# A change to a kernel

A Trainium2 kernel in Tile. Each change is traced through the code before it is run; then its result is given, and at the end why.

## The inputs

From the reference program:

~~~python
D_MODEL = 1024
BATCH = 1
SEQ = 512
DEPTH = 1
N_HEADS = 16
HEAD_DIM = 64
N_KV_GROUPS = 4
HEADS_PER_GROUP = N_HEADS // N_KV_GROUPS
CMP_BLOCK = 32
CMP_STRIDE = 16
CMP_HIDDEN = 256
SEL_BLOCK = 64
N_SELECT = 16
WINDOW = 512
NSA_Q_BLOCK = 64
FORCE = 1e4
CONV_DIM = D_MODEL
CONV_WIDTH = 3
N_MEM = 256
MEM_HEADS = 4
MEM_HEAD_DIM = D_MODEL // MEM_HEADS
REL_BUCKETS = 32
REL_MAX_DIST = 128
D_FF = 2816
EPS = 1e-6
NEG = -1e30
NSA_WIDTH = N_HEADS * HEAD_DIM
KV_WIDTH = N_KV_GROUPS * HEAD_DIM
MEM_WIDTH = MEM_HEADS * MEM_HEAD_DIM
IN_SPLITS = (NSA_WIDTH, 6 * KV_WIDTH, 3 * N_HEADS, 3 * CONV_DIM, MEM_WIDTH, 3 * D_MODEL)
IN_WIDTH = NSA_WIDTH + 6 * KV_WIDTH + 3 * N_HEADS + 3 * CONV_DIM + MEM_WIDTH + 3 * D_MODEL
CHUNK = 64
SWA_HEADS = 16
SWA_KV_HEADS = 2
SWA_HEAD_DIM = 64
SWA_GROUP = SWA_HEADS // SWA_KV_HEADS
SWA_WINDOW = 128
SWA_WIN_CHUNKS = SWA_WINDOW // CHUNK
SWA_BLOCK = 128
GLA_HEADS = 4
GLA_KEY_DIM = D_MODEL // 2
GLA_VAL_DIM = D_MODEL
def setup_inputs(seed=0):
    out = dict(first_inputs(seed))
    for name, value in second_inputs(seed + 1).items():
        if name != "x":
            out[name + "_2"] = value
    return out
def setup_inputs(seed=0):
    import zlib
    import numpy as np
    out = dict(_drawn_inputs(seed))
    spreads = {}
    factors = {'q_norm_g': 8.0,
     'k_norm_g': 8.0,
     'cmp_pe_k': 8.0,
     'cmp_pe_v': 4.072,
     'conv_b': 5.011,
     'mem_norm_g': 8.0,
     'mem_q_norm_g': 8.0,
     'mem_k_norm_g': 8.0,
     'ffn2_norm_g': 2.673,
     'norm_mix_w_2': 4.821,
     'b_gate_2': 8.0,
     'attn_sinks_2': 8.0,
     'gla_gate_b_2': 4.805,
     'gla_norm_w_2': 8.0,
     'norm_mem_q_w_2': 8.0,
     'norm_mem_kv_w_2': 8.0,
     'norm_ffn_w_2': 15.332,
     'norm_final_w_2': 8.06}
    for name, (base, spread) in spreads.items():
        noise = np.random.default_rng([zlib.crc32(name.encode()), seed]).standard_normal(out[name].shape)
        drawn = base * np.exp(spread * noise) if base else spread * noise
        out[name] = __import__('jax').numpy.asarray(drawn.astype(out[name].dtype))
    for name, factor in factors.items():
        out[name] = (out[name] * factor).astype(out[name].dtype)
    return out
~~~

## The kernel

This version passes the check below. Parts that the changes do not touch are left out, as marked.

~~~python
import math
from contextlib import ExitStack
import numpy as np
import concourse.bass as bass
from concourse import mybir
F32 = mybir.dt.float32
F32R = mybir.dt.float32r
I32 = mybir.dt.int32
AF = mybir.ActivationFunctionType
ALU = mybir.AluOpType
AX = mybir.AxisListType
P = 128
S = 512
D = 1024
KT = D // P
DFF = 2816
EPS = 1e-6
BIG = 1e30
NMEM = 256
WC = 1120
QK = 14
FGROUPS = ((0, 8), (8, 15), (15, 22))
LINE = 640
OFF = (0, 128, 384, 768)
OFF2 = (0, 128, 384, 640)
def _unit_t(w):
    k, n = w.shape
    return np.ascontiguousarray(
        w.reshape(k // P, P, n // P, P).transpose(2, 1, 0, 3).reshape(n // P, P, k)
    )
def _unit_m(w, ku):
    k, n = w.shape
    return np.ascontiguousarray(
        w.reshape(k // P // ku, ku, P, n).transpose(0, 2, 1, 3).reshape(k // P // ku, P, ku * n)
    )
def _col(v):
    return v.reshape(-1, P).T
def _bucket(n):
    large = 16 + (np.log(np.maximum(n, 1) / 16) / math.log(8) * 16).astype(np.int64)
    return np.where(n < 16, n, np.minimum(large, 31))
def _onehot(dist):
    m = np.zeros((33, dist.size), np.float32)
    ok = dist >= 0
    m[_bucket(np.maximum(dist, 0))[ok], np.nonzero(ok)[0]] = -1.0
    m[32, ~ok] = BIG
    return m
# ... lines 47 to 68 left out
    c["bm"] = bm.reshape(64, 4 * P)
    c["vmask"] = np.repeat((p[:, None] // 32 == np.arange(4)[None, :]).astype(np.float32), 64, axis=1)
    c["valid"] = (p[:, None] >= 31).astype(np.float32)
    same = (p[:, None] // 64) == (p[None, :] // 64)
    c["tri"] = (same & (p[:, None] > p[None, :])).astype(np.float32)
    c["chk"] = (p[:, None] // 64 == np.arange(2)[None, :]).astype(np.float32)
    qch = p[:, None] // 64
    kch = np.arange(256)[None, :] // 64 - 2
    c["swam"] = np.where((kch <= qch) & (kch >= qch - 2), 0.0, BIG).astype(np.float32)
    c["oh1"] = _onehot(511 - np.arange(LINE))
    b, e = np.meshgrid(np.arange(16), np.arange(64), indexing="ij")
    c["oh2"] = _onehot((-16 * (e - 31) + b - 31).reshape(-1))
    return {k: np.ascontiguousarray(v) for k, v in c.items()}
_COLS = (
    ("ffn1", 8), ("mix", 8), ("qn", 1), ("kn", 1), ("cw0", 8), ("cw1", 8), ("cw2", 8), ("cb", 8),
    ("memn", 8), ("mq", 2), ("mk", 2), ("ffn2", 8), ("mix2", 8), ("bg", 16), ("glan", 2),
    ("mq2", 8), ("mkv2", 8), ("ffn3", 8), ("fin", 8),
)
_OFF = {}
_n = 0
for _k, _w in _COLS:
    _OFF[_k] = _n
    _n += _w
NCOL = _n
def _arrays(i):
    i = {k: np.asarray(v) for k, v in i.items()}
    a = dict(("c_" + k, v) for k, v in _constants().items())
    a["xT"] = np.ascontiguousarray(i["x"][0].T.reshape(KT, P, S))
    for n, m in (("mem1", i["mem"]), ("mem2", i["mem_2"])):
        a[n] = np.ascontiguousarray(m[0].T.reshape(KT, P, NMEM).transpose(1, 0, 2).reshape(P, KT * NMEM))
    dup = lambda v: np.concatenate([v, v]).reshape(P, 1)
    cw = i["conv_w"][0]
    cols = dict(
        ffn1=_col(i["ffn1_norm_g"][0]), mix=_col(i["mix_norm_g"][0]), qn=dup(i["q_norm_g"][0]),
        kn=dup(i["k_norm_g"][0]), cw0=_col(cw[0]), cw1=_col(cw[1]), cw2=_col(cw[2]),
        cb=_col(i["conv_b"][0]), memn=_col(i["mem_norm_g"][0]), mq=_col(i["mem_q_norm_g"][0]),
        mk=_col(i["mem_k_norm_g"][0]), ffn2=_col(i["ffn2_norm_g"][0]), mix2=_col(i["norm_mix_w_2"][0]),
        bg=_col(i["b_gate_2"][0]), glan=_col(i["gla_norm_w_2"][0]), mq2=_col(i["norm_mem_q_w_2"][0]),
        mkv2=_col(i["norm_mem_kv_w_2"][0]), ffn3=_col(i["norm_ffn_w_2"][0]), fin=_col(i["norm_final_w_2"]),
    )
    a["cols"] = np.ascontiguousarray(np.concatenate([cols[k] for k, _ in _COLS], axis=1))
    pe = np.concatenate([np.concatenate([i["cmp_pe_k"][0].T] * 2), np.concatenate([i["cmp_pe_v"][0].T] * 2)], axis=1)
    a["pe"] = np.ascontiguousarray(pe)
    a["rel"] = np.ascontiguousarray(i["rel_bias"])
    a["sinks"] = np.ascontiguousarray(i["attn_sinks_2"])
    def ffn(n, wa, wb, wo):
        wab = np.stack([_unit_t(wa), _unit_t(wb)], axis=1)
        a[n + "_ab"] = wab.reshape(-1, P, D)
        for gi, (k0, k1) in enumerate(FGROUPS):
            a[f"{n}_o{gi}"] = _unit_t(wo[k0 * P:k1 * P])
    for n, wi, wo in (("f1", "ffn1_w_in", "ffn1_w_out"), ("f2", "ffn2_w_in", "ffn2_w_out")):
        w = i[wi][0]
        ffn(n, w[:, :DFF], w[:, DFF:], i[wo][0])
    ffn("f3", i["w_ffn_gate_2"][0], i["w_ffn_up_2"][0], i["w_ffn_down_2"][0])
    w = i["w_in"][0]
    a["m1_q"] = np.concatenate([_unit_t(np.concatenate([
        w[:, 256 * g:256 * (g + 1)], w[:, 1536 + 64 * g:1600 + 64 * g], w[:, 2048 + 64 * g:2112 + 64 * g]], axis=1))
        for g in range(4)])
    a["m1_c"] = _unit_t(w[:, 1024:1536])
    a["m1_v"] = np.concatenate([
        _unit_m(np.concatenate([w[:, 1792 + 128 * h:1920 + 128 * h], w[:, 2304 + 128 * h:2432 + 128 * h],
                                w[:, 2560 + 24 * h:2584 + 24 * h]], axis=1), 4) for h in range(2)])
    t = [_unit_t(w[:, 2608 + D * j:2608 + D * (j + 1)]) for j in range(7)]
    a["m1_f"] = np.ascontiguousarray(np.stack([t[4], t[0], t[1], t[2], t[5]], axis=1).reshape(-1, P, D))
    a["m1_qm"] = t[3]
    a["m1_gm"] = t[6]
    wm = i["w_mem_kv"][0]
    a["m1_km"] = _unit_t(wm[:, :D])
    a["m1_vm"] = np.concatenate([_unit_m(wm[:, D + 512 * h:D + 512 * (h + 1)], 2) for h in range(2)])
    a["m1_o"] = _unit_t(i["w_out"][0])
    a["cw1"] = np.concatenate([_unit_m(i["cmp_w1_k"][0], 4), _unit_m(i["cmp_w1_v"][0], 4)])
    w2k = i["cmp_w2_k"][0]
    a["cw2k"] = _unit_m(np.concatenate([w2k, w2k], axis=1), 2)
    a["cw2v"] = _unit_m(i["cmp_w2_v"][0], 2)
    w = i["w_in_2"][0]
    qa, ka, va, qg, kg, vg, gg, alr, gt = np.split(
        w, np.cumsum([1024, 128, 128, 512, 512, 1024, 1024, 16]).tolist(), axis=1)
    t0 = np.concatenate([alr, va, kg[:, :256], vg[:, :512]], axis=1)
    t1 = np.concatenate([kg[:, 256:], vg[:, 512:]], axis=1)
    a["m2_t0"] = np.concatenate([_unit_m(t0[:, 456 * j:456 * (j + 1)], 2) for j in range(2)])
    a["m2_t1"] = np.concatenate([_unit_m(t1[:, 384 * j:384 * (j + 1)], 2) for j in range(2)])
    a["m2_qg"] = _unit_t(qg)
    a["m2_gg"] = _unit_t(gg)
    a["m2_qa"] = _unit_t(qa)
    a["m2_ka"] = _unit_t(ka)
    a["m2_o"] = np.ascontiguousarray(np.stack(
        [_unit_t(gt[:, :D]), _unit_t(gt[:, D:]), _unit_t(i["w_attn_o_2"][0]), _unit_t(i["w_gla_o_2"][0])],
        axis=1).reshape(-1, P, D))
    a["m2_mo"] = _unit_t(i["w_mix_o_2"][0])
    gw = np.zeros((33, 512), np.float32)
    gw[:16] = i["gla_gate_w2_2"][0]
    gw[32] = i["gla_gate_b_2"][0]
    a["glw"] = gw
    a["x2_q"] = _unit_t(i["w_mem_q_2"][0])
    wm = i["w_mem_kv_2"][0]
    a["x2_k"] = _unit_t(wm[:, :256])
    a["x2_v"] = _unit_m(wm[:, 256:], 4)
    a["x2_o"] = np.ascontiguousarray(_unit_t(i["w_mem_o_2"][0]).reshape(2, 4, P, 256).transpose(0, 2, 1, 3)).reshape(2, P, D)
    return a
class _Net:
    def __init__(self, nc, tc, a, out, dbg=None):
        self.nc, self.tc, self.a, self.out, self.dbg = nc, tc, a, out, dbg or {}
        self.n = 0
    def name(self, s):
        self.n += 1
        return f"{s}{self.n}"
    def t(self, pool, shape, dt, tag, bufs=None):
        return pool.tile(shape, dt, tag=tag, name=self.name(tag), bufs=bufs)
    def pool(self, name, side=None):
        return self.tc.tile_pool(name=name, bufs=1, side=side, reuse_waits="tile")
    def ps(self, tag, shape=(P, S)):
        return self.t(self.pp, list(shape), F32, tag, self.PSB[tag])
    def psf(self, shape=(P, S)):
        self.pi = (self.pi + 1) % 7
        return self.ps("gsgtgst"[self.pi], shape)
    def mm(self, o, l, r, first, last):
        self.pm = self.nc.tensor.matmul(o, l, r, start=first, stop=last)
    def mm3(self, o, lh, ll, rh, rl, first, last):
        self.mm(o, lh, rh, first, False)
        self.mm(o, lh, rl, False, False)
        self.mm(o, ll, rh, False, last)
    def tr(self, o, i):
        self.nc.tensor.transpose(o, i, self.ident)
    def tt(self, o, x, y, op, e=None):
        (e or self.nc.vector).tensor_tensor(o, x, y, op=op)
    def mul(self, o, x, y, e=None):
        self.tt(o, x, y, ALU.mult, e)
    def ts(self, o, x, s1, op0, s2=None, op1=None):
        if op1 is None:
            self.nc.vector.tensor_scalar(o, x, s1, None, op0=op0)
        else:
            self.nc.vector.tensor_scalar(o, x, s1, s2, op0=op0, op1=op1)
    def stt(self, o, x, s, y, op0, op1):
        self.nc.vector.scalar_tensor_tensor(o, x, s, y, op0=op0, op1=op1)
    def act(self, o, x, f, **k):
        return self.nc.scalar.activation(o, x, f, **k)
    def copy(self, o, x):
        self.nc.scalar.copy(o, x)
    def split(self, h, l, x):
        self.copy(h, x)
        self.tt(l, x, h.bitcast(F32), ALU.subtract)
    def dump(self, key, ap):
        if key in self.dbg:
            self.nc.sync.dma_start(self.dbg[key], ap)
    def cc(self, key, j=0):
        o = _OFF[key] + j
        return self.cols[:, o:o + 1]
    def w(self, arr, u, n, split=False):
        nc = self.nc
        if (arr, u) in self.pre:
            return self.pre.pop((arr, u))
        self.wi += 1
        wp, wc, nb = self.wps[self.wi % len(self.wps)]
        raw = self.t(wp, [P, wc], F32, "wr", nb)
        h = self.t(wp, [P, wc], F32R, "wh", nb)
        l = self.t(wp, [P, wc], F32R, "wl", nb)
        def load(s, e):
            nc.sync.dma_start(raw[:, s], self.a[arr][u][:, s])
            self.copy(h[:, s], raw[:, s])
            self.tt(l[:, s], raw[:, s], h[:, s].bitcast(F32), ALU.subtract, e)
        e = self.wes[self.wi % len(self.wes)]
        if split:
            return [lambda: load(slice(0, n // 2), e), lambda: load(slice(n // 2, n), nc.gpsimd), h, l]
        load(slice(0, n), e)
        return h, l
    def chunk(self, ps, arr, u, mh, ml, nk=KT):
        h, l = self.w(arr, u, nk * P)
        for k in range(nk):
            c = slice(k * P, (k + 1) * P)
            self.mm3(ps, h[:, c], l[:, c], mh[k], ml[k], k == 0, k == nk - 1)
            if k == self.half and self.mid:
                mid, self.mid = self.mid, None
                mid()
    def moving(self, arr, u0, n, ku, ah, al, nt, tags, evac):
        ps = [self.ps(tags[i], (P, n)) if tags else self.psf((P, n)) for i in range(nt)]
        nu = KT // ku
        for u in range(nu):
            h, l = self.w(arr, u0 + u, ku * n)
            for i in range(nt):
                ti = slice(i * P, i * P + P)
                for kk in range(ku):
                    k = ku * u + kk
                    c = slice(kk * n, kk * n + n)
                    self.mm(ps[i], ah[k][:, ti], h[:, c], k == 0, False)
                    self.mm(ps[i], al[k][:, ti], h[:, c], False, False)
                    self.mm(ps[i], ah[k][:, ti], l[:, c], False, k == KT - 1)
                if u == nu - 1:
                    evac(i, ps[i])
    def rsqrt(self, pool, v, shape, tag):
        y = self.t(pool, shape, F32, tag + "y", 1)
        t = self.t(pool, shape, F32, tag + "t", 1)
        self.ts(t.bitcast(I32), v.bitcast(I32), 1, ALU.logical_shift_right)
        self.ts(y.bitcast(I32), t.bitcast(I32), -1.0, ALU.mult, float(0x5F3759DF), ALU.add)
        for _ in range(3):
            self.mul(t, v, y)
            self.stt(t, t, -0.5, y, ALU.mult, ALU.mult)
            self.stt(y, t, 1.5, y, ALU.add, ALU.mult)
        return y
    def row_rms(self, acc, nt, tag, bufs):
        g = self.g
        ps = self.ps("t", (P, 8))
        for i in range(nt):
            self.mm(ps[:, 2 * i:2 * i + 2], acc[:, i * P:(i + 1) * P], self.ones, True, True)
        v = self.t(g, [P, 8], F32, "rsv", 2)
        self.ts(v[:, :2 * nt], ps[:, :2 * nt], 1.0 / D, ALU.mult, EPS, ALU.add)
        y = self.rsqrt(g, v[:, :2 * nt], [P, 2 * nt], "rs" + str(nt))
        rc = self.t(g, [P, nt], F32, tag + "c", bufs)
        self.nc.vector.tensor_copy(rc, y.rearrange("p (a b) -> p a b", b=2)[:, :, 0])
        rh = self.t(g, [P, nt], F32R, "rsh", 2)
        rl = self.t(g, [P, nt], F32R, "rsl", 2)
        self.split(rh, rl, rc)
        return rc, rh, rl
    def row_cast(self, rh, rl, nt, tag, bufs):
        g = self.g
        pb = self.ps("t", (P, nt * P))
        for i in range(nt):
            o = pb[:, i * P:(i + 1) * P]
            self.mm(o, rh[:, i:i + 1].to_broadcast([P, P]), self.identr, True, False)
            self.mm(o, rl[:, i:i + 1].to_broadcast([P, P]), self.identr, False, True)
        rb = self.t(g, [P, nt * P], F32, tag + "b", bufs)
        self.copy(rb, pb)
        return rb
    def begin_norm(self, key=None):
        self.nk = key
        self.acc = self.t(self.g, [P, S], F32, "acc", 1)
        self.xh, self.xl = [], []
    def norm_sq(self, j, e=None):
        x = self.X[j]
        sq = self.t(self.g, [P, S], F32, "sq", 2) if j else self.acc
        if e and j < 6:
            self.mul(sq, x, x, e)
        else:
            self.act(sq, x, AF.Square)
        if j:
            self.tt(self.acc, self.acc, sq, ALU.add, e)
    def norm_x(self, j):
        if self.nk:
            h = self.t(self.g, [P, S], F32R, "xs", 16)
            l = self.t(self.g, [P, S], F32R, "xs", 16)
            gc = self.cc(self.nk, j)
            self.last = self.nc.scalar.activation(h, self.X[j], AF.Copy, scale=gc)
            self.stt(l, self.X[j], gc, h.bitcast(F32), ALU.mult, ALU.subtract)
            self.xh.append(h)
            self.xl.append(l)
    def end_norm(self):
        self._r = self._rb = None
    @property
    def rc(self):
        if self._r is None:
            self._r = self.row_rms(self.acc, 4, "r", 1)
        return self._r[0]
    @property
    def rb(self):
        if self._rb is None:
            self.rc
            self._rb = self.row_cast(*self._r[1:], 4, "r", 1)
        return self._rb
    def spill(self, j):
        self.nc.sync.dma_start(self.xd[j], self.X[j])
    def reload(self):
        self.X = [self.t(self.g, [P, S], F32, "x", 8) for _ in range(KT)]
        for j in range(KT):
            self.nc.sync.dma_start(self.X[j], self.xd[j])
    def setup(self):
        nc, a, g = self.nc, self.a, self.g
        self.X = [self.t(g, [P, S], F32, "x", 8) for _ in range(KT)]
        self.cols = self.t(g, [P, NCOL], F32, "cols", 1)
        nc.gpsimd.dma_start(self.cols, a["cols"])
        warm = self.t(g, [P, S], F32, "sq", 2)
        nc.vector.memset(warm, 0.0)
        ps = self.ps("o")
        for _ in range(2):
            self.mm(ps, warm[:, :P], warm, True, True)
        self.act(warm[:, 0:2], warm[:, 0:2], AF.Copy)
        ws = [self.w("f1_ab", u, D, split=True) for u in range(2)]
        for j in range(KT):
            nc.sync.dma_start(self.X[j], a["xT"][j])
            if j < 4:
                ws[j % 2][j // 2]()
        for u in range(2):
            self.pre["f1_ab", u] = ws[u][2:]
        def load(key, pool=g):
            src = a["c_" + key]
            t = self.t(pool, list(src.shape), F32, key, 1)
            nc.sync.dma_start(t, src)
            return t
        self.ident = load("ident")
        self.ones = load("ones")
        self.identr = self.t(g, [P, P], F32R, "identr", 1)
        nc.vector.tensor_copy(self.identr, self.ident)
        self.ind = load("ind")
        self.im = load("im")
        self.valid = load("valid")
        self.load = load
        self.qs = self.t(g, [P, 3], F32, "qs", 1)
        self.ts(self.qs[:, 0:1], self.cc("qn"), -0.125, ALU.mult)
        o = _OFF["mq"]
        self.ts(self.qs[:, 1:3], self.cols[:, o:o + 2], -1.0 / 16, ALU.mult)
        o = _OFF["bg"]
        self.bg5 = self.t(g, [P, 16], F32, "bg5", 1)
        self.ts(self.bg5, self.cols[:, o:o + 16], 0.5, ALU.mult)
    def tables(self, p):
        nc, a = self.nc, self.a
        box = {}
        def line(key, width, n):
            def go():
                if "rel" not in box:
                    box["rel"] = self.t(p, [33, 16], F32, "rel", 1)
                    nc.vector.memset(box["rel"], 1.0)
                    nc.gpsimd.dma_start(box["rel"][0:32], a["rel"])
                oh = self.load(key, pool=p)
                box[key] = self.t(p, [16, 2 * width], F32, key + "l", 1)
                for j in range(2):
                    ps = self.ps("t", (16, width))
                    s = slice(width * j, width * (j + 1))
                    self.mm(ps, box["rel"], oh[:, s], True, True)
                    nc.vector.tensor_copy(box[key][:, s], ps)
            return go
        def rows(j):
            def go():
                s = slice(2 * j, 2 * j + 2)
                nc.gpsimd.dma_start(self.dline[s], self.drel[s, None, :].to_broadcast([2, P, LINE]))
            return go
        def cmpline():
            nc.gpsimd.dma_start(self.drel, box["oh1"])
            nc.gpsimd.dma_start(self.dcmp, box["oh2"])
        def cmprows(i, k):
            def go():
                dc = self.dcmp
                nc.gpsimd.dma_start(
                    self.dtabc[16 * k:16 * k + 16, i].rearrange("b (h c) -> b h c", c=32),
                    bass.AP(tensor=dc.tensor, offset=dc.offset + 31 - k - 8 * i, ap=[[64, 16], [1024, 16], [1, 32]]))
            return go
        st = [line("oh1", LINE // 2, 2), line("oh2", 512, 2), cmpline]
        st += [rows(j) for j in range(8)]
        st += [cmprows(i, k) for i in range(4) for k in range(8)]
        return st
    def tick(self, n=1):
        for _ in range(n):
            if self.todo:
                self.todo.pop(0)()
    def ffn(self, key, scale, hook, lag=1):
        nc = self.nc
        with self.pool(key) as p:
            self.wps = [self.wps[0], (p, D, 2)]
            for gi, (k0, k1) in enumerate(FGROUPS):
                uh, ul = [], []
                wait = []
                for c in range(k0, k1):
                    pa, pb = self.psf(), self.psf()
                    if c == 0:
                        ws = [self.w(key + "_ab", u, D) for u in range(2)]
                        for k in range(KT):
                            s = slice(k * P, (k + 1) * P)
                            for ps, (h, l) in zip((pa, pb), ws):
                                self.mm3(ps, h[:, s], l[:, s], self.xh[k], self.xl[k], k == 0, k == KT - 1)
                    else:
                        self.chunk(pa, key + "_ab", 2 * c, self.xh, self.xl)
                        if c == lag:
                            with self.tc.issue_after(self.pm.ins):
                                self.rb
                        self.chunk(pb, key + "_ab", 2 * c + 1, self.xh, self.xl)
                    if c == lag - 1:
                        with self.tc.issue_after(self.pm.ins):
                            self.rc
                    wait.append((pa, pb))
                    if c < lag:
                        continue
                    for pa, pb in wait:
                        z = self.t(p, [P, S], F32, "z", 3)
                        self.mul(z, pa, self.rb)
                        self.act(z, z, AF.Silu)
                        self.mul(z, z, self.rb)
                        u = self.t(p, [P, S], F32, "u", 2)
                        self.mul(u, z, pb)
                        h = self.t(p, [P, S], F32R, "uh", 8)
                        l = self.t(p, [P, S], F32R, "ul", 8)
                        self.split(h, l, u)
                        uh.append(h)
                        ul.append(l)
                        self.tick()
                    wait = []
                last = gi == len(FGROUPS) - 1
                for n in range(KT):
                    po = self.psf()
                    self.chunk(po, f"{key}_o{gi}", n, uh, ul, k1 - k0)
                    self.stt(self.X[n], po, scale, self.X[n], ALU.mult, ALU.add)
                    self.tick()
                    if last:
                        hook(n)
            self.tick(len(self.todo))
            self.wps = self.wps[:1]
    def stack(self, qh_tile, x, e):
        o, r = slice(64 * e, 64 * e + 64), slice(64 - 64 * e, 128 - 64 * e)
        self.copy(qh_tile[o], x[o])
        self.tt(qh_tile[r], x[o], qh_tile[o].bitcast(F32), ALU.subtract)
    def kstack(self, kh, kl, x, e):
        o, r = slice(64 * e, 64 * e + 64), slice(64 - 64 * e, 128 - 64 * e)
        self.copy(kh[o], x[o])
        self.copy(kh[r], x[o])
        self.tt(kl[o], x[o], kh[o].bitcast(F32), ALU.subtract)
        self.tt(kl[r], x[o], kh[o].bitcast(F32), ALU.subtract)
    def halves(self, p, o, po, e):
        own, oth = slice(64 * e, 64 * e + 64), slice(64 - 64 * e, 128 - 64 * e)
        t = self.t(p, [P, S], F32, "half", 1)
        self.copy(t[own], po[oth])
        self.tt(o[own], po[own], t[own], ALU.add)
    def gate(self, p, arr, u, bias=None, tag="tg", bufs=2):
        pg = self.ps("g")
        self.chunk(pg, arr, u, self.xh, self.xl)
        z = self.t(p, [P, S], F32, tag, bufs)
        self.mul(z, pg, self.rb)
        if bias is None:
            self.act(z, z, AF.Tanh, scale=0.5)
        else:
            self.act(z, z, AF.Tanh, scale=0.5, bias=bias)
        return z
    def mem_prep(self, p, keep, key, gain, box):
        acc = self.t(p, [P, NMEM], F32, "macc", 1)
        box["h"], box["l"] = [], []
        def step(k):
            def go():
                raw = self.t(p, [P, NMEM], F32, "mraw", 2)
                self.nc.sync.dma_start(raw, self.a[key][:, k * NMEM:(k + 1) * NMEM])
                sq = acc if k == 0 else self.t(p, [P, NMEM], F32, "msq", 2)
                self.act(sq, raw, AF.Square)
                if k:
                    self.tt(acc, acc, sq, ALU.add)
                h = self.t(keep, [P, NMEM], F32R, "mh", KT)
                l = self.t(keep, [P, NMEM], F32R, "ml", KT)
                gc = self.cc(gain, k)
                self.act(h, raw, AF.Copy, scale=gc)
                self.stt(l, raw, gc, h.bitcast(F32), ALU.mult, ALU.subtract)
                box["h"].append(h)
                box["l"].append(l)
            return go
        def rms():
            box["rc"], *box["r"] = self.row_rms(acc, 2, "rm", 1)
        def cast():
            box["rb"] = self.row_cast(*box["r"], 2, "rm", 1)
        return [step(k) for k in range(KT)] + [rms, cast]
    def mem_kv(self, p):
        nc, bm, im = self.nc, self.bm, self.im
        with self.pool("memr") as q:
            mh, ml, mrc, mrb = (self.mem[k] for k in ("h", "l", "rc", "rb"))
            kr = []
            for c in range(KT):
                ps = self.ps("g", (P, NMEM))
                self.chunk(ps, "m1_km", c, mh, ml)
                k = self.t(q, [P, NMEM], F32, "kr", KT)
                self.mul(k, ps, mrb)
                kr.append(k)
            with self.tc.issue_after(self.pm.ins):
                self.rb
            vh = [self.t(p, [P, D], F32R, f"vmh{i}", 1) for i in range(2)]
            vl = [self.t(p, [P, D], F32R, f"vml{i}", 1) for i in range(2)]
            for hf in range(2):
                pv = [self.ps("g") for _ in range(2)]
                for u in range(4):
                    h, l = self.w("m1_vm", 4 * hf + u, 1024)
                    for i in range(2):
                        for kk in range(2):
                            k = 2 * u + kk
                            c = slice(kk * S, kk * S + S)
                            ti = slice(i * P, i * P + P)
                            f, e = k == 0, k == KT - 1
                            self.mm(pv[i], mh[k][:, ti], h[:, c], f, False)
                            self.mm(pv[i], ml[k][:, ti], h[:, c], False, False)
                            self.mm(pv[i], mh[k][:, ti], l[:, c], False, e)
                for i in range(2):
                    t = self.t(self.g, [P, S], F32, "sq", 2)
                    self.ts(t, pv[i], mrc[:, i:i + 1], ALU.mult)
                    s = slice(hf * S, hf * S + S)
                    self.split(vh[i][:, s], vl[i][:, s], t)
            st = self.ps("t", (4, NMEM))
            for c in range(KT):
                sq = self.t(q, [P, NMEM], F32, "ksq", 2)
                self.act(sq, kr[c], AF.Square)
                self.mm(st, im[:, 4 * (c // 2):4 * (c // 2) + 4], sq, c == 0, c == 7)
            r = self.head_scale(q, st, NMEM, 4)
            kh, kl = [], []
            for c in range(KT):
                ps = self.ps("t", (P, NMEM))
                self.mm(ps, bm[:, (c // 2) * P:(c // 2 + 1) * P], r, True, True)
                self.stt(kr[c], ps, self.cc("mk", c % 2), kr[c], ALU.mult, ALU.mult)
                h = self.t(p, [P, NMEM], F32R, "kmh", KT)
                l = self.t(p, [P, NMEM], F32R, "kml", KT)
                self.split(h, l, kr[c])
                kh.append(h)
                kl.append(l)
        return kh, kl, vh, vl
    def head_scale(self, p, st, n, rows):
        v = self.t(p, [rows, n], F32, f"hv{n}", 1)
        self.ts(v, st, EPS, ALU.add)
        y = self.rsqrt(p, v, [rows, n], f"hn{n}")
        r = self.t(p, [64, n], F32R, f"hr{n}", 1)
        self.nc.vector.memset(r.bitcast(F32), 0.0)
        self.copy(r[0:rows], y)
        self.tt(r[32:32 + rows], y, r[0:rows].bitcast(F32), ALU.subtract)
        return r
    def mem_q(self, c0, c1):
        qr = []
        for c in range(c0, c1):
            ps = self.ps("g")
            self.chunk(ps, "m1_qm", c, self.xh, self.xl)
            t = self.t(self.g, [P, S], F32, "x", 8)
            self.mul(t, ps, self.rb)
            qr.append(t)
        return qr
    def mem_heads(self, qr, kh, kl, vh, vl):
        bm = self.bm
        with self.pool("memh") as q:
            st = self.ps("t", (4, S))
            for c in range(KT):
                sq = self.t(self.g, [P, S], F32, "sq", 2)
                self.act(sq, qr[c], AF.Square)
                self.mm(st, self.im[:, 4 * (c // 2):4 * (c // 2) + 4], sq, c == 0, c == 7)
            r = self.head_scale(q, st, S, 4)
            for h in range(4):
                tg = [self.gate(q, "m1_gm", 2 * h + d, bufs=2) for d in range(2)]
                qh, ql = [], []
                for d in range(2):
                    ps = self.ps("t")
                    self.mm(ps, bm[:, h * P:(h + 1) * P], r, True, True)
                    x = qr[2 * h + d]
                    self.stt(x, ps, self.qs[:, 1 + d:2 + d], x, ALU.mult, ALU.mult)
                    a = self.t(q, [P, S], F32R, "qh", 4)
                    b = self.t(q, [P, S], F32R, "ql", 4)
                    self.split(a, b, x)
                    qh.append(a)
                    ql.append(b)
                pt = self.softmax_mem(q, [(qh[d], ql[d], kh[2 * h + d], kl[2 * h + d]) for d in range(2)], 3)
                pt = self.turn_mem(q, pt)
                for d in range(2):
                    po = self.ps("o")
                    c = slice((2 * h + d) * P, (2 * h + d + 1) * P)
                    for m in range(2):
                        self.mm3(po, vh[m][:, c], vl[m][:, c], pt[m][0], pt[m][1], m == 0, m == 1)
                    t = self.t(self.g, [P, S], F32, "x", 8)
                    self.stt(t, tg[d], 1.0, po, ALU.add, ALU.mult)
                    self.M.append(t)
    def softmax_mem(self, q, parts, np_, on_act=()):
        pr = self.t(q, [P, 4, NMEM], F32, "pm", 3)
        nm = self.t(q, [P, 4], F32, "nm", 2)
        sm = self.t(q, [P, 4], F32, "sm", 2)
        for i in range(4):
            ps = self.ps("s", (P, NMEM))
            ti = slice(i * P, i * P + P)
            seq = []
            for part in parts:
                if np_ == 3:
                    qh, ql, kh, kl = part
                    seq += [(qh, kh), (qh, kl), (ql, kh)]
                else:
                    qs, kh, kl = part
                    seq += [(qs, kh), (qs, kl)]
            for n, (x, y) in enumerate(seq):
                self.mm(ps, x[:, ti], y, n == 0, n == len(seq) - 1)
            self.nc.vector.tensor_reduce(nm[:, i:i + 1], ps, op=ALU.min, axis=AX.X)
            self.act(pr[:, i], ps, AF.Exp, scale=-1.0, bias=nm[:, i:i + 1], accum_out=sm[:, i:i + 1])
        rs = self.t(q, [P, 4], F32, "rsm", 2)
        self.nc.vector.reciprocal(rs, sm)
        for i in range(4):
            if i in on_act:
                self.act(pr[:, i], pr[:, i], AF.Copy, scale=rs[:, i:i + 1])
# ... lines 634 to 636 left out
    def turn_mem(self, q, pr):
        out = []
        for m in range(2):
            pt = self.ps("t")
            for i in range(4):
                self.tr(pt[:, i * P:(i + 1) * P], pr[:, i, m * P:(m + 1) * P])
            h = self.t(q, [P, S], F32R, f"pmh{m}", 1)
            l = self.t(q, [P, S], F32R, f"pml{m}", 1)
            self.split(h, l, pt)
            out.append((h, l))
        return out
    def cmp_src(self, p, kv):
        src = []
        for c in range(2):
            ps = self.ps("g")
            self.chunk(ps, "m1_c", 2 * kv + c, self.xh, self.xl)
            t = self.t(p, [P, S], F32, "kcr", 4)
            self.mul(t, ps, self.rb)
            src.append(t.rearrange("p (i l) -> p l i", l=16))
        return src
# ... lines 657 to 717 left out
        ps = self.ps("t", (P, P))
# ... lines 719 to 747 left out
    def nsa_qk(self, p, g):
        box = {}
        for go in self.nsa_qk_steps(p, g, box):
            go()
        return box[g]
    def nsa_qk_steps(self, p, g, box):
        raw = []
        def go(c):
            ps = self.ps("g")
            self.chunk(ps, "m1_q", 3 * g + c, self.xh, self.xl)
            t = self.t(p, [P, S], F32, "qk", QK)
            self.mul(t, ps, self.rb)
            raw.append(t)
            if c == 2:
                box[g] = self.nsa_norm(p, raw)
        return [lambda: go(0), lambda: go(1), lambda: go(2)]
# ... lines 764 to 791 left out
    def nsa_v(self, p, hf):
        vt = self.t(p, [P, 4, 4, P], F32R, "vt", 1)
        gt = self.t(p, [P, 4, 24], F32, "gt", 2)
        def evac(i, ps):
            t = self.t(p, [P, 4, 64], F32, "vtmp", 1)
            self.ts(t, ps[:, :256].rearrange("p (a b) -> p a b", a=4), self.rc[:, i:i + 1], ALU.mult)
            self.split(vt[:, i, :, 0:64], vt[:, i, :, 64:128], t)
            self.act(gt[:, i], ps[:, 256:280], AF.Tanh, scale=self.rc5[:, i:i + 1])
            self.ts(gt[:, i], gt[:, i], 0.5, ALU.mult, 0.5, ALU.add)
        self.moving("m1_v", 2 * hf, 280, 4, self.xh, self.xl, 4, "gggt", evac)
        return vt, gt
# ... lines 803 to 806 left out
        ps = self.ps("s")
# ... lines 808 to 864 left out
    def nsa_turn(self, p, sp, js):
        n = sum(S - P * j for j in js)
        pt = self.ps("t", (P, n))
        c = 0
        for j in js:
            for i in range(j, 4):
                self.tr(pt[:, c:c + P], sp[:, OFF[i] + j * P:OFF[i] + (j + 1) * P])
                c += P
        ph = self.t(p, [P, n], F32R, f"pth{js[0]}", 1)
        pl = self.t(p, [P, n], F32R, f"ptl{js[0]}", 1)
        self.split(ph, pl, pt)
        return ph, pl
    def nsa_apply(self, po, vt, vi, js, parts, first, last):
        c = 0
        for j in js:
            w = S - P * j
            self.mm(po[:, j * P:], vt[:, j, vi], parts[0][:, c:c + w], first and j == 0, False)
            self.mm(po[:, j * P:], vt[:, j, vi], parts[1][:, c:c + w], False, last and j == js[-1])
            c += w
    def nsa_conv(self, p, c):
        nc = self.nc
        pr = []
        def go(j):
            ps = self.ps("g")
            self.chunk(ps, "m1_f", 5 * c + j, self.xh, self.xl)
            t = self.t(p, [P, S], F32, "cv", 4)
            self.mul(t, ps, self.rb)
            pr.append(t)
        def end():
            u, cg, b = pr
            self.mul(u, u, cg, nc.gpsimd)
            y = self.t(p, [P, S], F32, "cv", 4)
            self.ts(y, u, self.cc("cw2", c), ALU.mult, self.cc("cb", c), ALU.add)
            self.stt(y[:, 1:], u[:, :S - 1], self.cc("cw1", c), y[:, 1:], ALU.mult, ALU.add)
            self.stt(y[:, 2:], u[:, :S - 2], self.cc("cw0", c), y[:, 2:], ALU.mult, ALU.add)
            self.mul(b, b, y, nc.gpsimd)
            tg = self.gate(p, "m1_f", 5 * c + 4)
            self.stt(b, tg, 1.0, b, ALU.add, ALU.mult)
            self.tt(self.M[c], self.M[c], b, ALU.add, nc.gpsimd)
        return [lambda: go(3), lambda: go(2), lambda: go(1), end]
    def nsa_gate(self, p, c, o):
        tg = self.gate(p, "m1_f", 5 * c)
        self.stt(o, tg, 1.0, o, ALU.add, ALU.mult)
        self.tt(self.M[c], self.M[c], o, ALU.add, self.nc.gpsimd)
    def nsa(self, p):
# ... lines 910 to 912 left out
        for k in range(32):
# ... lines 914 to 917 left out
            if st == 0:
                o = self.t(p, [P, S], F32, "o", 2)
                fill = self.nsa_conv(p, c)
                if c % 2 and g < 3:
                    fill = self.nsa_qk_steps(p, g + 1, qk) + fill
                per = -(-len(fill) // 4)
# ... lines 924 to 927 left out
            def mid():
                turn.append(self.nsa_turn(p, sp, (0,)))
                turn.append(self.nsa_turn(p, sp, (1, 3)))
# ... lines 931 to 936 left out
            sc = iter((None, None))
            if k < 31 and k != 15:
                sc = self.nsa_scores(p, (k + 1) // 2, 1 - br, (*qk[(k + 1) // 8], vg[1]))
            turn.append(self.nsa_turn(p, sp, (2,)))
# ... lines 941 to 953 left out
            if k == 15:
                vg = self.nsa_v(p, 1)
            if k % 8 == 7 and k < 31:
                pc[g + 1] = self.nsa_cmp(p, g + 1, qk[g + 1][0], vg[1])
            if k == 15:
# ... lines 959 to 970 left out
            def between(c):
                def go(u):
                    if u < 3:
                        qr.extend(self.mem_q(c + u, c + u + 1))
                return go
# ... lines 976 to 980 left out
    def mix1(self):
        nc, g = self.nc, self.g
        self.M = []
        with self.pool("m1k") as kp:
# ... lines 985 to 994 left out
            self.rc5 = self.t(g, [P, 4], F32, "rc5", 1)
            self.ts(self.rc5, self.rc, 0.5, ALU.mult)
            with self.pool("att") as p:
                self.rn = self.t(p, [64, S], F32R, "rn", 1)
# ... lines 999 to 1016 left out
    def tok(self, arr, widths, tm):
        c0 = 0
        u = 0
        for n in widths:
            def evac(i, ps):
                self.act(tm[i][:, c0:c0 + n], ps, AF.Copy, scale=self.rc[:, i:i + 1])
            self.moving(arr, u, n, 2, self.xh, self.xl, 4, None, evac)
            u += 4
            c0 += n
    def gla(self, keep):
        nc = self.nc
        osum = self.t(keep, [P, 16], F32, "os", 1)
        with self.pool("gla") as p:
# ... lines 1030 to 1045 left out
            def gates(c):
                ps = self.ps("g")
                self.chunk(ps, "m2_gg", c, self.xh, self.xl)
                z = self.t(keep, [P, S], F32, "og", 16)
                self.mul(z, ps, self.rb)
                th = self.t(self.g, [P, S], F32, "sq", 2)
                self.act(th, z, AF.Tanh, scale=0.5)
                self.stt(z, th, 1.0, z, ALU.add, ALU.mult)
                sg.append(z)
            for pr in range(2):
# ... lines 1056 to 1059 left out
                for hh in range(2):
                    ps = self.ps("g")
                    self.chunk(ps, "m2_qg", 2 * pr + hh, self.xh, self.xl)
                    t = self.t(self.g, [P, S], F32, "sq", 2)
                    self.stt(t, ps, 128.0 ** -0.5, self.rb, ALU.mult, ALU.mult)
                    h = self.t(p, [P, S], F32R, "qgh", 2)
                    l = self.t(p, [P, S], F32R, "qgl", 2)
# ... lines 1067 to 1168 left out
    def swa(self, keep, ogh, ogl):
        nc = self.nc
        oah, oal = [], []
        with self.pool("swa") as p:
# ... lines 1173 to 1180 left out
            t = self.t(self.g, [P, S], F32, "sq", 2)
            self.mul(t, ps, self.rb)
            kst = []
            for e in range(2):
# ... lines 1185 to 1189 left out
            def queries(c):
                ps = self.ps("g")
                self.chunk(ps, "m2_qa", c, self.xh, self.xl)
                t = self.t(p, [P, S], F32, "qr", 2)
                self.stt(t, ps, -0.125, self.rb, ALU.mult, ALU.mult)
                for e in range(2):
                    q = self.t(p, [P, S], F32R, "q", 3)
                    self.stack(q, t, e)
                    qst[2 * c + e] = q
            def scores(h):
                return self.swa_scores(p, h, qst.pop(h), kst[h // 8], swam, sk, nsk) if h < 16 else iter((0, 0))
            queries(0)
            *_, sp = scores(0)
            for h in range(16):
# ... lines 1204 to 1209 left out
                def mid():
                    for js in ((0, 2), (1, 3)):
                        turn.append(self.swa_turn(p, sp, js))
                self.mid = mid
                self.half = 5
                if e == 0 and c < 7:
                    queries(c + 1)
                if e:
                    mid, self.mid = self.mid, None
                    gb = self.gate(self.g, "m2_o", 4 * c + 1, self.bg5[:, 8 + c:9 + c], "sq", 2)
                    self.half, self.mid = 2, mid
                    pb = self.ps("g")
                    self.chunk(pb, "m2_o", 4 * c + 3, ogh, ogl)
                if self.mid:
                    self.mid = None
# ... lines 1225 to 1231 left out
                if e:
                    m = self.t(self.g, [P, S], F32, "x", 8)
                    self.stt(m, gb, 1.0, pb, ALU.add, ALU.mult)
                    self.M.append(m)
                    hh = self.t(keep, [P, S], F32R, "oah", 8)
# ... lines 1237 to 1282 left out
    def swa_apply(self, po, va, js, parts):
        c = 0
        for j in js:
            w = 256 if j < 3 else 128
            dst = po[:, j * P:j * P + w]
            self.mm(dst, va[j], parts[0][:, c:c + w], j == 0, False)
            self.mm(dst, va[j], parts[1][:, c:c + w], False, j == 3)
            c += w
# ... lines 1291 to 1310 left out
    def const_r(self, pool, key):
        src = self.a["c_" + key]
        r = self.t(pool, list(src.shape), F32R, key, 1)
        with self.pool(self.name("cr")) as q:
            t = self.t(q, list(src.shape), F32, key + "f", 1)
            self.nc.sync.dma_start(t, src)
            self.nc.vector.tensor_copy(r, t)
        return r
    def xattn_kv(self, p):
        with self.pool("xap") as q:
            box = {}
            for go in self.mem_prep(q, p, "mem2", "mkv2", box):
                go()
            mh, ml, mrc, mrb = (box[k] for k in ("h", "l", "rc", "rb"))
            kst = []
            for c in range(2):
# ... lines 1327 to 1335 left out
        def xv(vx):
            def evac(i, ps):
                t = self.t(p, [P, 4, 64], F32, "vxt", 2)
                self.ts(t, ps.rearrange("p (a b) -> p a b", a=4), mrc[:, i:i + 1], ALU.mult)
                v = self.t(p, [P, 4, P], F32R, "vx", 2)
                self.split(v[:, :, 0:64], v[:, :, 64:128], t)
                vx.append(v)
            self.moving("x2_v", 0, 256, 4, mh, ml, 2, "gg", evac)
        self.xv = xv
        return kst, []
    def xattn(self):
        p, (kst, vx) = self.xp, self.xkv
        if True:
            qs, pr, oh, ol = [], {}, [], []
            def scores(hd):
                pr[hd] = self.softmax_mem(p, [(qs[hd], *kst[hd])], 2, (1,))
# ... lines 1352 to 1366 left out
            for c in range(2):
                ps = self.ps("g")
                self.chunk(ps, "x2_q", c, self.xh, self.xl)
                t = self.t(p, [P, S], F32, "qr", 2)
                self.stt(t, ps, -0.125, self.rb, ALU.mult, ALU.mult)
                for e in range(2):
                    q = self.t(p, [P, S], F32R, "q", 4)
# ... lines 1374 to 1394 left out
    def run(self):
# ... lines 1396 to 1402 left out
        with ExitStack() as es:
            self.g = es.enter_context(tc.tile_pool(name="glob", bufs=1))
            self.wps = [(es.enter_context(tc.tile_pool(name="wts", bufs=1)), WC, 3)]
            self.wi = 0
            self.pp = es.enter_context(tc.tile_pool(name="psum", bufs=1, space=bass.MemoryType.PSUM))
            dp = es.enter_context(tc.tile_pool(name="dram", bufs=1, space=bass.MemoryType.DRAM))
            self.xd = dp.tile([KT, P, S], F32, name="xd")
            self.dline = dp.tile([16, P, LINE], F32, name="dline")
            self.drel = dp.tile([16, LINE], F32, name="drel")
            self.dcmp = dp.tile([16, 1024], F32, name="dcmp")
            self.dtabc = dp.tile([P, 4, 512], F32, name="dtabc")
# ... lines 1414 to 1418 left out
            def step(key, spill, late=False):
                self.begin_norm(key)
                def hook(n):
                    if spill:
                        self.spill(n)
                    if key is None:
                        self.finish(n)
                    self.norm_x(n)
                    if not late:
                        self.norm_sq(n)
                self.hook = hook
                return hook
            def done(tag):
                if tag in self.dbg:
                    for j in range(KT):
                        nc.sync.dma_start(self.dbg[tag][j], self.X[j])
# ... lines 1435 to 1472 left out
            for j in range(KT):
                y = self.Y[j]
                self.mul(y, y, self.rb, nc.gpsimd if j % 3 == 2 else None)
                nc.sync.dma_start(self.out[j], y)
            self.ypool.__exit__(None, None, None)
    def finish(self, n):
        if n == 0:
            self.ypool = self.pool("outp", "right")
            self.yp = self.ypool.__enter__()
            self.Y = []
        y = self.t(self.yp, [P, S], F32, "y", 8)
        self.act(y, self.X[n], AF.Copy, scale=self.cc("fin", n))
        self.Y.append(y)
    def deferred(self, step, key, spill, late=False):
        box = {}
        def hook(n):
            if n == 0:
                box["h"] = step(key, spill, late)
            box["h"](n)
        return hook
    def pending(self, key, spill, step, late=False):
        self.hook = self.deferred(step, key, spill, late)
_DEBUG = ()
def kernel(**inputs):
# ... lines 1497 to 1501 left out
    aps = {k: nc.dram_tensor(k, v.shape, F32, kind="ExternalInput").ap() for k, v in arrays.items()}
    out = nc.dram_tensor("out", (KT, P, S), F32, kind="ExternalOutput").ap()
# ... lines 1504 to 1509 left out
~~~

## The check

Each version is built for the chip and then run in the instruction-level simulator with its race detector on. The run must end, and the outputs must be finite and agree with the reference within bounds. A version can fail by a data race, a semaphore race, a deadlock, NaN or inf, wrong values, a read of memory that it has not written, or a refusal by the build. The simulator fills memory that was never written with NaN and refuses most reads of bytes that still belong to an earlier tile. Tile gives a tile its slot at its first write; tiles of one tag take their slots in the order in which the code first writes them, while other ready work may be reordered; a deadlock over slots is found when the kernel is built.

## Change 1, to the kernel above

~~~diff
--- before.py
+++ after.py
@@ -266,7 +266,7 @@
         return y
     def row_rms(self, acc, nt, tag, bufs):
         g = self.g
-        ps = self.ps("t", (P, 8))
+        ps = self.ps("o", (P, 8))
         for i in range(nt):
             self.mm(ps[:, 2 * i:2 * i + 2], acc[:, i * P:(i + 1) * P], self.ones, True, True)
         v = self.t(g, [P, 8], F32, "rsv", 2)
@@ -280,7 +280,7 @@
         return rc, rh, rl
     def row_cast(self, rh, rl, nt, tag, bufs):
         g = self.g
-        pb = self.ps("t", (P, nt * P))
+        pb = self.ps("o", (P, nt * P))
         for i in range(nt):
             o = pb[:, i * P:(i + 1) * P]
             self.mm(o, rh[:, i:i + 1].to_broadcast([P, P]), self.identr, True, False)
@@ -295,7 +295,7 @@
     def norm_sq(self, j, e=None):
         x = self.X[j]
         sq = self.t(self.g, [P, S], F32, "sq", 2) if j else self.acc
-        if e and j < 6:
+        if e:
             self.mul(sq, x, x, e)
         else:
             self.act(sq, x, AF.Square)
@@ -426,11 +426,11 @@
                         self.chunk(pa, key + "_ab", 2 * c, self.xh, self.xl)
                         if c == lag:
                             with self.tc.issue_after(self.pm.ins):
-                                self.rb
+                                self.rc
                         self.chunk(pb, key + "_ab", 2 * c + 1, self.xh, self.xl)
-                    if c == lag - 1:
+                    if c == lag:
                         with self.tc.issue_after(self.pm.ins):
-                            self.rc
+                            self.rb
                     wait.append((pa, pb))
                     if c < lag:
                         continue
~~~

### Trace

1. Hunks in order.
   - `row_rms`: `ps` moves from PSUM tag `"t"` to `"o"`, shape (P, 8).
   - `row_cast`: `pb` moves from `"t"` to `"o"`, shape (P, nt*P), at most 512 fp32 columns.
   - `norm_sq`: with an engine given, j = 6 and 7 now also square with `self.mul(sq, x, x, e)` rather than ScalarE Square.
   - `ffn`: `self.rc` moves from after pb at c == lag-1 to between pa and pb at c == lag. `self.rb` moves from between pa and pb to after pb at c == lag.

2. Does tag `"o"` exist, and does it have room? `setup` already writes `ps = self.ps("o")` at (P, S), one full 2 KiB bank. The new tiles need 32 bytes, 1024 bytes (nt = 2) or 2048 bytes (nt = 4) per partition. Each fits one bank, and no tag grows. The value of `PSB["o"]` is in a left-out line, so one slot is assumed as the hard case.

3. With one slot, can `row_rms` and `row_cast` block each other? `row_rms` writes `ps[:, 2*i:2*i+2]` for i = 0..3, and its only reader is `self.ts(v[:, :2 * nt], ps[:, :2 * nt], ...)`. That reader waits on nothing belonging to `row_cast`, so the slot frees. `row_cast` then writes pb, whose only reader is `self.copy(rb, pb)`. The two tiles never need to be live together.

4. Are those reads fully written? For nt = 4, columns 0..7 are written by four matmuls of two columns each, all with start. Start clears bits over the bank but not data, as the Trainium skill says under PSUM, so earlier closed pairs keep their values. In `row_cast`, quarter i opens with start and closes with its second matmul before quarter i+1 opens. No open group is cleared.

5. Does an `"o"` tile stay open across a `row_rms` call in `ffn`? `psf` cycles `"gsgtgst"`, which never names o. For lag = 1, c = 0 takes two psf tiles and c = 1 two more; these four wait for rb. `row_cast` now needs o, not one of those tags, so it cannot be held behind pa or pb. The `setup` tile on o has only two matmul writers and no reader, so it frees before any norm.

6. Trips of the `ffn` loop with lag = 1.
   - c = 0: pa, pb filled; `wait` holds one pair; `continue`.
   - c = 1: pa chunk, then `self.rc` behind its last matmul, pb chunk, then `self.rb` behind pb's last matmul. `wait` holds two pairs, then `self.mul(z, pa, self.rb)` runs twice.
   - c = 2 and onward, to the last trip 21: neither branch is taken; rb is cached.

   `row_rms` itself calls `self.mm`, which resets `self.pm`; the pb chunk resets it again before the second `issue_after`. The NoSync edges therefore point from an earlier matmul to later ones, with no cycle.

7. Could rb be read before it is made? The rb property calls `self.rc`, already cached in `_r`, then `row_cast`. The first use is in the `for pa, pb in wait` loop, after the new place. With lag = 2, rc falls at c = 2 and rb after its pb; three pairs wait, six of the seven places in the psf sequence, as before. Acc is read later than before and is not replaced until the last group's hook begins the next norm.

8. `norm_sq` for j = 6, 7: operands are `X[j]` and `sq`, both SBUF [P, S] fp32 tiles. GpSimd or VectorE may both take them; no PSUM operand appears. j = 7 writes a `"sq"` tile, then `self.tt(self.acc, self.acc, sq, ALU.add, e)` on e. Tile orders this read of sq, and reuse of the two sq slots follows the unchanged code order. The square is the same to fp32 rounding. Nothing is lost in value.

9. Other callers. `mem_prep`'s `rms` and `cast` steps are closed tick by tick if queued, each freeing o. `mem_kv` opens only g tiles before `self.rb`, and t only afterwards. `mem_heads` opens `po` on o and reads only the M output afterwards; its gates use rb, cached by `mem_kv`. `tok` reaches rc in evac while four psf tiles are open, none on o. `xattn` reaches `self.rb` after a g chunk.

10. Does `xattn_kv`, or the first rb in `gla`, run inside an open o tile? `xattn_kv` runs its `mem_prep` steps at once. Where it is called, and which o tiles `swa`, `nsa` and `gla` hold at that point, is in left-out lines. A call inside an open `po` with one slot would be a slot deadlock at build if what still has to use `po` depends on that call. No printed line shows such a nesting.

11. Weighing: no printed line yields a fault. The riskiest new access is pb on the o slot; `self.copy(rb, pb)` closes it by freeing the slot without any other o tile. The remaining risk is a slot deadlock from an unseen nesting of step 10. The forecast is a pass.

Verdict before the run: it passes the check (chance of passing: 80 in 100).

### Result

The version passed the check.

## Why change 1 passed

A near version deadlocked:

~~~text
DeadlockException: Deadlock detected!
Tile t77_397 (needed by I-398, InstMatmult from kernel.py::185) is waiting for a slot of tag 't' of pool 'psum' (bufs=2); all of that tag's slots are held by t54_247, t63_310.
Tile wh153_735 (needed by I-738, InstTensorCopy from kernel.py::206) is waiting for a slot of tag 'wh' of pool 'wts' (bufs=3); all of that tag's slots are held by wh106_494, wh121_573, wh137_654.
Tile wr204_988 (needed by I-991, InstDMACopy from kernel.py::226) is waiting for a slot of tag 'wr' of pool 'wts' (bufs=3); all of that tag's slots are held by wr152_734, wr168_815, wr188_906.
[cut]
~~~

From that version to this one:

~~~diff
--- before.py
+++ after.py
@@ -267,5 +267,5 @@
     def row_rms(self, acc, nt, tag, bufs):
         g = self.g
-        ps = self.ps("t", (P, 8))
+        ps = self.ps("o", (P, 8))
         for i in range(nt):
             self.mm(ps[:, 2 * i:2 * i + 2], acc[:, i * P:(i + 1) * P], self.ones, True, True)
@@ -281,5 +281,5 @@
     def row_cast(self, rh, rl, nt, tag, bufs):
         g = self.g
-        pb = self.ps("t", (P, nt * P))
+        pb = self.ps("o", (P, nt * P))
         for i in range(nt):
             o = pb[:, i * P:(i + 1) * P]
~~~

The easiest place to break is `row_cast`, now called after the pb chunk at `c == lag`. By then the pairs in `wait`, and this trip's pair that joins them next, hold PSUM tiles that only `self.mul(z, pa, self.rb)` and `self.mul(u, z, pb)` free, and both follow the cast. Its tile must therefore find a slot that none of those tiles holds; `pb = self.ps("o", (P, nt * P))` does that, since `psf` never names o.

The near version kept "t" there. Counting names with a lag of 2 (the call is left out; the numbers fit), t54 is pa of c = 1 and t63 is pb of c = 2, nine names later. After t63 come three weight names, seven in `row_rms` (67 to 73) and three more weight names, so t77 is the cast's tile. The message says both slots of 't' are held by t54 and t63: they wait for rb, and rb waits for them. The wh and wr lines are likely stalls behind this.

The row_rms tile, t67, is first written before t63, so it likely had its slot and gave it back; the cast's line is decisive. That t54 and t63 hold their slots until their last readers comes from the code; the message names them as the holders. In the kernel before the change, "t" was safe for the cast because `self.rb` stood before the pb chunk, with t63 unwritten.

On a chip. No chip run of this version is shown, and a pass in the simulator leaves that open.

The trace in hindsight. The forecast was right. Step 5 decided it: `psf` never names o, so the cast "cannot be held behind pa or pb". Step 7 is false in "six of the seven places in the psf sequence, as before": with lag 2 the earlier kernel called rb before pb of c = 2 was written, with five tiles open and one on t; now six are open, two on t. Step 6 ran lag 1 only, while the names fit lag 2. Steps 2 and 10 rested on left-out lines; the pass settles that no nesting inside an open o tile deadlocks the build, but not how many slots o has.

To carry over. When a helper that yields a scaling factor is called later, list the PSUM tiles already waiting for that factor, by tag and slot count, at the call's new place. The helper's own tile needs a slot that those tiles do not hold.
